# A change to a kernel

A Trainium2 kernel in Tile. Each change is traced through the code before it is run; then its result is given, and at the end why.

## The inputs

From the reference program:

~~~python
D_MODEL = 2048
BATCH = 1
SEQ = 1024
DEPTH = 1
DEC_BATCH = 8
DEC_SEQ = 8
PAST_LEN = 4096
PAGE_SIZE = 128
D_MIX = D_MODEL
HEAD_DIM_A = 64
D_A = (3 * D_MIX) // 8
H_A = D_A // HEAD_DIM_A
D_B = D_MIX // 4
G_B = 4
C_B = D_B // G_B
CHUNK_B = 128
D_C = D_MIX - D_A - D_B
DH_C = 128
H_C = D_C // DH_C
CHUNK_C = 128
CONV_W = 4
PATTERNS = ((128, 1), (512, 4), (2048, 16))
WIN_MAX = 2048
BLK_A = 128
N_BUCKETS = 32
MAX_DIST = 2048
EPS = 1e-6
_SIZES = (D_A, D_A, D_A, D_A, D_B, D_B, D_B, 2 * D_C, D_C, D_C, D_C, H_C, H_C)
D_IN = sum(_SIZES)
SPLIT_IDX = tuple(int(s) for s in np.cumsum(_SIZES)[:-1])
kernel_name = 'hybrid_dilated_gmlp_mlstm_decoder_step'
_first_inputs = setup_inputs
_narrow_inputs = setup_inputs
~~~

The reference program's inputs, by name, type and shape:

~~~text
x_prompt: float32 [1, 1024, 2048]
x_sample: float32 [8, 8, 2048]
c_prompt: float32 [1, 2048]
c_sample: float32 [8, 2048]
cache_k_win: float32 [1, 8, 2048, 12, 64]
cache_v_win: float32 [1, 8, 2048, 12, 64]
state_conv: float32 [1, 8, 3, 1536]
state_C: float32 [1, 8, 6, 128, 128]
state_n: float32 [1, 8, 6, 128]
state_m: float32 [1, 8, 6]
rel_bias: float32 [32, 12]
norm_g: float32 [1, 2048]
ada_w: float32 [1, 2048, 6144]
ada_b: float32 [1, 6144]
w_in: float32 [1, 2048, 8460]
qn_g: float32 [1, 64]
kn_g: float32 [1, 64]
sgu_g: float32 [1, 512]
sgu_w: float32 [1, 4, 128, 128]
sgu_b: float32 [1, 4, 128]
conv_w: float32 [1, 4, 1536]
conv_b: float32 [1, 1536]
f_bias: float32 [1, 6]
i_bias: float32 [1, 6]
hn_g: float32 [1, 768]
w_out: float32 [1, 2048, 2048]
~~~

## The kernel

This version passes the check below. Parts that the changes do not touch are left out, as marked.

~~~python
import math
from collections import deque
from contextlib import ExitStack
import numpy as np
import concourse.bass as bass
import concourse.tile as tile
from concourse import mybir
FT = mybir.dt.float32
FR = mybir.dt.float32r
I32 = mybir.dt.int32
AF = mybir.ActivationFunctionType
OP = mybir.AluOpType
AX = mybir.AxisListType
D = 2048
NPR = 1024
NB = 8
NT = 8
NSM = NB * NT
TOK = NPR + NSM
CH = ((0, 384), (384, 384), (768, 320))
BLK = ((0, 128, 256), (0, 128, 256), (0, 128, 192))
KT = 16
HA, HC, GB = 12, 6, 4
EPS = 1e-6
NEG = -1.0e30
LB = 1376
CSC = 128 ** -0.5
def _tiles():
    t = [("vb", g) for g in range(GB)]
    t += [("va", 0), ("va", 1), ("va", 4), ("va", 5)]
    for h in range(HC):
        t += [("vc", h), ("oc", h), ("zc", h), ("qc", h), ("kc", h)]
    t += [("va", 2), ("va", 3), ("ka", 0), ("ka", 1), ("qa", 0), ("qa", 1)]
    for g in range(GB):
        t += [("ub", g), ("zb", g)]
    t += [("ka", 2), ("ka", 3), ("qa", 2), ("qa", 3)]
    t += [("ka", 4), ("ka", 5), ("qa", 4), ("qa", 5)]
    t += [("za", p) for p in range(6)]
    return t
TILES = _tiles()
_OFF = {}
_o = 0
for _n, _w in (("qa", 768), ("ka", 768), ("va", 768), ("za", 768), ("ub", 512), ("vb", 512), ("zb", 512),
               ("qc", 768), ("kc", 768), ("vc", 768), ("oc", 768), ("zc", 768), ("ic", 6), ("fc", 6)):
    _OFF[_n] = _o
    _o += _w
_FIELDS = (
    ("ident", 128), ("cmask", 128), ("bcmask", 64), ("bc01", 64), ("bm01", 8), ("half", 32), ("ones", 1),
    ("gif", 38), ("mA", 8), ("mN", 16), ("adab", 48), ("ng", 16), ("qg", 1), ("kg", 1), ("sg", 4),
    ("convw", 48), ("convb", 12), ("hng", 6), ("ifb", 1), ("n0", 48), ("m0", 8), ("rel", 12),
)
FO = {}
_o = 0
for _n, _w in _FIELDS:
    FO[_n] = (_o, _w)
    _o += _w
NCST = _o
class Weights:
    def __init__(self, nc, pool, jobs):
        self.nc, self.pool, self.jobs = nc, pool, jobs
        self.raw, self.parts = {}, {}
        self.nd = self.ns = self.n = 0
    def dma_to(self, j):
        while self.nd <= min(j, len(self.jobs) - 1):
            src, nk = self.jobs[self.nd]
            t = self.pool.tile([128, 512], FT, tag="wraw", name="wraw", bufs=4)
            d = t[:, :nk * 128]
            self.nc.sync.dma_start(d.rearrange("p (j c) -> p j c", j=2) if len(src.shape) == 3 else d, src)
            self.raw[self.nd] = t
            self.nd += 1
    def split_to(self, j):
        while self.ns <= min(j, len(self.jobs) - 1):
            self.dma_to(self.ns)
            n = self.jobs[self.ns][1] * 128
            raw = self.raw.pop(self.ns)
            wh = self.pool.tile([128, 512], FR, tag="wh", name="wh", bufs=4)
            wl = self.pool.tile([128, 512], FR, tag="wl", name="wl", bufs=4)
            self.nc.scalar.copy(wh[:, :n], raw[:, :n])
            self.nc.gpsimd.tensor_tensor(wl[:, :n], raw[:, :n], wh[:, :n].bitcast(FT), op=OP.subtract)
            self.parts[self.ns] = (wh, wl)
            self.ns += 1
    def get(self, ahead=True):
        j = self.n
        self.n += 1
        if ahead:
            self.split_to(j + 2)
            self.dma_to(j + 5)
        return self.parts.pop(j)
def body(tc, I, O):
    nc = tc.nc
    V, S, T, G, SP = nc.vector, nc.scalar, nc.tensor, nc.gpsimd, nc.sync
    stack = ExitStack()
    PS = bass.MemoryType.PSUM
    def pool(name, st=None, **kw):
        return (st or stack).enter_context(tc.tile_pool(name=name, **kw))
    cp = pool("consts", bufs=1)
    wp = pool("weights", bufs=1)
    up = pool("slots", bufs=33)
    ph1 = ExitStack()
    mm = pool("mm", ph1, bufs=4, space=PS)
    ev = pool("ev", ph1, bufs=1)
    bgs = ExitStack()
    bgp = pool("bgp", bgs, bufs=1, space=PS)
    def slot(name, dt=FT):
        return up.tile([128, TOK], dt, tag="s", name=name)
    def et(name="e"):
        return ev.tile([128, 388], FT, tag="e", name=name, bufs=7)
    def bank(name="bg"):
        return bgp.tile([128, 512], FT, tag="bg", name=name, bufs=4)
    skew = tc.dram_tile([HA, 128, LB], FT, name="skew")
    vbD = tc.dram_tile([GB, 128, TOK], FT, name="vbD")
    qD = tc.dram_tile([6, 128, NPR], FT, name="qD")
    zD = tc.dram_tile([6, 128, TOK], FT, name="zD")
    yD = tc.dram_tile([KT, 128, TOK], FT, name="yD")
    ngD = tc.dram_tile([HC, TOK], FT, name="ngD")
    wcD = tc.dram_tile([HC, 16], FT, name="wcD")
    oD = tc.dram_tile([KT, 128, TOK], FT, name="oD")
    def dap(t, off, ap):
        return bass.AP(tensor=t.tensor, offset=t.offset + off, ap=ap)
    hp, lp, stores = deque(), deque(), deque()
    state = {"acc": 0.0, "rate": 1.0}
    def later(f, n=3):
        stores.append([n, f])
    def step(q):
        while q:
            try:
                next(q[0])
                return True
            except StopIteration:
                q.popleft()
        return False
    def age():
        for s in stores:
            s[0] -= 1
        while stores and stores[0][0] <= 0:
            stores.popleft()[1]()
    def drain(q):
        while step(q):
            age()
    def tick():
        age()
        step(hp)
        state["acc"] += state["rate"]
        while state["acc"] >= 1.0:
            state["acc"] -= 1.0
            step(lp)
    def weave(*gens):
        gens = deque(gens)
        while gens:
            g = gens.popleft()
            try:
                next(g)
                gens.append(g)
                yield
            except StopIteration:
                pass
    def flush():
        while stores:
            stores.popleft()[1]()
    cst = cp.tile([128, NCST], FT, name="cst")
    SP.dma_start(cst, I["cst"])
    def C(name, a=None, b=None, rows=128, r0=0):
        o, w = FO[name]
        a = 0 if a is None else a
        b = w if b is None else b
        return cst[r0:r0 + rows, o + a:o + b]
    ident = C("ident")
    def rsqrt(out, a, p, shape, tag):
        t = ev.tile([128, 32], FT, tag="rs", name="rs", bufs=2)
        n = int(np.prod(shape[1:]))
        t = t[:p, :n]
        if len(shape) == 3:
            t = t.rearrange("p (a b) -> p a b", a=shape[1])
        V.tensor_scalar(out.bitcast(I32), a.bitcast(I32), -0.5, 1597463007.0, op0=OP.mult, op1=OP.add)
        for _ in range(4):
            V.tensor_tensor(t, out, out, op=OP.mult)
            V.scalar_tensor_tensor(t, t, -0.5, a, op0=OP.mult, op1=OP.mult)
            V.scalar_tensor_tensor(out, t, 1.5, out, op0=OP.add, op1=OP.mult)
    NST = 4
    win, wout = I["win"], I["wout"]
    def wsrc(t, i, k0, nk):
        return t[i, :, k0 * 128:(k0 + nk) * 128]
    jobs = []
    for g in range(8):
        for j in range(0, NST, 2):
            jobs.append((win[j:j + 2, :, 256 * g:256 * g + 256].rearrange("j p c -> p j c"), 4))
    for j in range(NST, len(TILES)):
        for q in range(4):
            jobs.append((wsrc(win, j, 4 * q, 4), 4))
    KA = list(range(10, 16)) + list(range(6, 10))
    KB = list(range(6))
    for dm in range(KT):
        jobs += [(wsrc(wout, dm, k0, nk), nk) for k0, nk in ((10, 4), (14, 2), (6, 4))]
    for dm in range(KT):
        jobs += [(wsrc(wout, dm, k0, nk), nk) for k0, nk in ((0, 4), (4, 2))]
    W = Weights(nc, wp, jobs)
    def products(ps, n, wh, wl, rows, t0, first, last):
        for i, (rh, rl) in enumerate(rows):
            a = slice(i * 128, (i + 1) * 128)
            T.matmul(ps[:, :n], wh[:, a], rh[:, t0:t0 + n], start=first and i == 0, stop=False)
            T.matmul(ps[:, :n], wh[:, a], rl[:, t0:t0 + n], start=False, stop=False)
            T.matmul(ps[:, :n], wl[:, a], rh[:, t0:t0 + n], start=False, stop=last and i == len(rows) - 1)
    ND9 = 9
    gate = cp.tile([128, KT, ND9], FT, name="gate")
    sel = cp.tile([96, 128], FR, name="sel")
    knew = cp.tile([128, 2, 2, NSM], FT, name="knew")
    qg8 = cp.tile([128, 1], FT, name="qg8")
    V.tensor_scalar(qg8, C("qg"), 0.125, None, op0=OP.mult)
    t = et("sel")
    SP.dma_start(t[:96, :128], I["sel"][:96])
    V.tensor_copy(sel, t[:96, :128])
    st0 = ExitStack()
    s0 = pool("start", st0, bufs=1)
    def big(name, p=128):
        return s0.tile([p, TOK], FT, tag="big", name=name, bufs=5)
    def token_sums(ps, sq, first, last):
        for c, (t0, n) in enumerate(CH):
            T.matmul(ps[32 * c:32 * c + 32, :n], C("ones").to_broadcast([128, 32]), sq[:, t0:t0 + n], start=first,
                     stop=last, skip_group_check=True)
    def token_rsqrt(ps, n, out, wait):
        t = et("ts")
        S.copy(t[0:64, :384], ps[0:64, :384])
        S.copy(t[64:96, :320], ps[64:96, :320])
        yield
        ps = bank("tr")
        for j in range(2):
            T.transpose(ps[:, 96 * j:96 * j + 96], t[:96, 128 * j:128 * j + 128], ident[:96, :96])
        T.transpose(ps[:, 192:256], t[:64, 256:384], ident[:64, :64])
        T.transpose(ps[:, 256:288], t[64:96, 192:320], ident[64:96, 64:96])
        ss, rs = et("ss")[:, 0:9], et("rs9")[:, 0:9]
        V.tensor_scalar(ss.rearrange("p (c j) -> p j c", c=3), ps[:, :288].rearrange("p (j c x) -> p j c x", j=3, c=3)[:, :, :, 0],
                        1.0 / n, EPS, op0=OP.mult, op1=OP.add)
        rsqrt(rs, ss, 128, (128, 9), "r")
        for _ in range(wait):
            yield
        for c, (t0, n) in enumerate(CH):
            ps = bank("rb")
            for j, o in enumerate(BLK[c]):
                T.transpose(ps[:, o:o + 128], rs[:, 3 * c + j:3 * c + j + 1].to_broadcast([128, 128]), ident)
            S.copy(out[:, t0:t0 + n], ps[:, :n])
            yield
    csp = s0.tile([128, KT, 32], FT, name="csp")
    G.memset(csp, 0.0)
    c9 = csp[:, :, 0:ND9]
    ctt = et("ctt")[:, :KT * ND9].rearrange("p (k r) -> p k r", k=KT)
    SP.dma_start(c9, I["cT"])
    S.activation(ctt, c9, AF.Tanh, scale=0.5)
    V.tensor_scalar(c9, c9, 0.5, None, op0=OP.mult)
    V.scalar_tensor_tensor(c9, ctt, 1.0, c9, op0=OP.add, op1=OP.mult)
    xs = [slot("x") for _ in range(KT)]
    def x_dma(c):
        t0, n = CH[c]
        for k in range(KT):
            SP.dma_start(xs[k][:, t0:t0 + n], I["xT"][k][:, t0:t0 + n])
    adr = deque()
    ada_n, ada_max = [0], [8]
    def ada_dma(n):
        while ada_n[0] < min(n, ada_max[0]):
            g, i = divmod(ada_n[0], 8)
            t = s0.tile([128, 2, 512], FT, tag="ad", name="ad", bufs=4)
            SP.dma_start(t, I["adaw"][g, :, 1024 * i:1024 * i + 1024].rearrange("p (k c) -> p k c", k=2))
            adr.append(t)
            ada_n[0] += 1
    used = [0]
    def ada_set(ps, s_):
        ada_dma(used[0] + 4)
        for i in range(2):
            t = adr.popleft()
            for r in range(2):
                j = 2 * i + r
                T.matmul(ps[32 * j:32 * j + 32, :], csp[:, 4 * s_ + j, :], t[:, r, :], start=(s_ == 0), stop=(s_ == 3),
                         skip_group_check=True)
        used[0] += 2
    def ada_sum(ps):
        t = [et("at")[:, :256] for _ in range(2)]
        for i in range(2):
            S.copy(t[i], ps[:, 256 * i:256 * i + 256])
        return t
    def ada_turn(t):
        ps = bank("at")
        for r in range(4):
            T.transpose(ps[:, 128 * r:128 * r + 128], t[r // 2][:, 128 * (r % 2):128 * (r % 2) + 128], ident)
        s = ev.tile([128, 4, ND9], FT, tag="ads", name="ads", bufs=2)
        V.tensor_reduce(s, ps.rearrange("p (r q x) -> p r x q", r=4, q=4)[:, :, 0:ND9, :], axis=AX.X, op=OP.add)
        return s
    rbc = s0.tile([128, TOK], FT, tag="big", name="rbc", bufs=5)
    st = {}
    def sums(c, q):
        t0, n = CH[c]
        if q == 0:
            st[c] = bank("st")
        for j in range(4):
            x = xs[4 * q + j][:, t0:t0 + n]
            sq = slot("sq")[:, :n]
            if j % 2 and c == 0:
                V.tensor_tensor(sq, x, x, op=OP.mult)
            elif j == 3:
                G.tensor_tensor(sq, x, x, op=OP.mult)
            else:
                S.activation(sq, x, AF.Square)
            T.matmul(st[c][32 * j:32 * j + 32, :n], C("ones").to_broadcast([128, 32]), sq, start=(q == 0),
                     stop=(q == 3), skip_group_check=True)
    def root(c):
        t0, n = CH[c]
        t = et("ts")
        S.copy(t[:, :n], st[c][:, :n])
        ps = bank("tr")
        for j, o in enumerate(BLK[c]):
            T.transpose(ps[:, 128 * j:128 * j + 128], t[:, o:o + 128], ident)
        ss, rs = et("ss")[:, 0:3], et("rs3")[:, 0:3]
        V.tensor_reduce(ss, ps[:, :384].rearrange("p (j q x) -> p j x q", j=3, q=4)[:, :, 0, :], axis=AX.X, op=OP.add)
        V.tensor_scalar(ss, ss, 1.0 / D, EPS, op0=OP.mult, op1=OP.add)
        rsqrt(rs, ss, 128, (128, 3), "r")
        yield
        ps = bank("rb")
        for j, o in enumerate(BLK[c]):
            T.transpose(ps[:, o:o + 128], rs[:, j:j + 1].to_broadcast([128, 128]), ident)
        S.copy(rbc[:, t0:t0 + n], ps[:, :n])
        for k in range(6):
            scaled(k, G if k > 1 else V, slice(t0, t0 + n))
    hH, hL = [], []
    def scaled(k, eng, a=slice(0, TOK)):
        eng.tensor_tensor(xs[k][:, a], xs[k][:, a], rbc[:, a], op=OP.mult)
    def modulation(g, ads):
        md = ev.tile([128, 2, 2, ND9], FT, tag="md", name="md", bufs=2)
        k = 2 * g
        a4 = ads.rearrange("p (k s) r -> p k s r", k=2)
        V.tensor_tensor(md[:, :, 0, :], a4[:, :, 0, :], C("adab", k, k + 2)[:, :, None].to_broadcast([128, 2, ND9]), op=OP.add)
        V.tensor_tensor(md[:, :, 1, :], a4[:, :, 1, :], C("adab", KT + k, KT + k + 2)[:, :, None].to_broadcast([128, 2, ND9]),
                        op=OP.add)
        V.scalar_tensor_tensor(md[:, :, 1, :], md[:, :, 1, :], 1.0, C("ng", k, k + 2)[:, :, None].to_broadcast([128, 2, ND9]),
                               op0=OP.add, op1=OP.mult)
        return [md[:, 0], md[:, 1]]
    def modulate(k, md, t0=0, t1=TOK):
        x = xs[k]
        if t0 == 0:
            hH.append(slot("hH", FR))
        H = hH[k]
        V.tensor_scalar(x[:, t0:min(t1, NPR)], x[:, t0:min(t1, NPR)], md[:, 1, 0:1], md[:, 0, 0:1], op0=OP.mult,
                        op1=OP.add)
        if t1 == TOK:
            x3 = x[:, NPR:].rearrange("p (b t) -> p b t", b=NB)
            V.tensor_tensor(x3, x3, md[:, 1, 1:9][:, :, None].to_broadcast([128, NB, NT]), op=OP.mult)
            V.tensor_tensor(x3, x3, md[:, 0, 1:9][:, :, None].to_broadcast([128, NB, NT]), op=OP.add)
        S.copy(H[:, t0:t1], x[:, t0:t1])
    def modulate_low(k, t0=0, t1=TOK):
        if t0 == 0:
            hL.append(slot("hL", FR))
        V.tensor_tensor(hL[k][:, t0:t1], xs[k][:, t0:t1], hH[k][:, t0:t1].bitcast(FT), op=OP.subtract)
    def ada_group(g):
        ps = bank("ad")
        for s_ in range(4):
            ada_set(ps, s_)
            if s_ < 3:
                yield
        t = ada_sum(ps)
        yield
        ads = ada_turn(t)
        if g < 2:
            md01.extend(modulation(g, ads))
        elif g < 8:
            md = modulation(g, ads)
            for k in range(2):
                modulate(2 * g + k, md[k])
                yield
            modulate_low(2 * g)
            yield
            modulate_low(2 * g + 1)
        else:
            k = 4 * (g - 8)
            for r in range(4):
                V.tensor_scalar(gate[:, k + r, :], ads[:, r, :],
                                C("adab", 2 * KT + k + r, 2 * KT + k + r + 1), None, op0=OP.add)
        yield
    def bias_vectors():
        for _ in range(8):
            yield
        while hp:
            yield
        for i in range(4):
            a = slice(i * 344, (i + 1) * 344)
            oh, ca, r = et("oh"), et("ca"), et("r")
            SP.dma_start(oh[:32, :344], I["onehot"][:, a])
            SP.dma_start(ca[:HA, :344], I["cadd"][:, a])
            for _ in range(7):
                yield
            ps = bank("bv")
            T.matmul(ps[:HA, :344], C("rel", rows=32), oh[:32, :344], start=True, stop=True)
            V.tensor_tensor(r[:HA, :344], ps[:HA, :344], ca[:HA, :344], op=OP.add)
            SP.dma_start(skew[:, :, a], r[:HA, None, :344].to_broadcast([HA, 128, 344]))
            yield
    def big(name, p=128):
        return s0.tile([p, TOK], FT, tag="big", name=name, bufs=5)
    ifw = []
    def gate_weights():
        raw = s0.tile([128, 1024], FT, tag="ad", name="ifr", bufs=4)
        SP.dma_start(raw[:, :512], I["wif"])
        w = s0.tile([128, KT, 2, 32], FR, tag="ad", name="ifw", bufs=4)
        r3 = raw[:, :512].rearrange("p (k c) -> p k c", k=KT)
        S.copy(w[:, :, 0, :], r3)
        V.tensor_tensor(w[:, :, 1, :], r3, w[:, :, 0, :].bitcast(FT), op=OP.subtract)
        ifw.append(w)
    accs = [big(f"acc{j}") for j in range(NST)]
    groups = [ada_group(g) for g in range(8)]
    md01 = []
    roots = [root(c) for c in range(3)]
    def start_product(j, c, ws, ks):
        t0, n = CH[c]
        ps = mm.tile([128, 512], FT, tag="mm", name="mm")
        o = 256 * (j % 2)
        for i, (wh, wl) in enumerate(ws):
            rows = [(hH[k], hL[k]) for k in ks[2 * i:2 * i + 2]]
            products(ps, n, wh[j // 2][:, o:o + 256], wl[j // 2][:, o:o + 256], rows, t0, i == 0, i == len(ws) - 1)
        a = accs[j][:, t0:t0 + n]
        if ks[0] == 0:
            V.tensor_copy(a, ps[:, :n])
        else:
            V.tensor_tensor(a, a, ps[:, :n], op=OP.add)
    def part(ks, t0, t1):
        for k in ks:
            modulate(k, md01[k], t0, t1)
        for k in ks:
            modulate_low(k, t0, t1)
    def weights():
        return tuple(zip(*(W.get(False) for _ in range(2))))
    x_dma(0)
    ada_dma(4)
    for q in range(4):
        sums(0, q)
    next(roots[0])
    next(groups[0])
    next(groups[0])
    next(roots[0], None)
    next(groups[0])
    next(groups[0])
    W.dma_to(1)
    x_dma(1)
    ada_max[0] = 16
    ada_dma(12)
    W.split_to(1)
    sums(1, 0)
    sums(1, 1)
    next(groups[0])
    part((0, 1), 0, 384)
    w0 = weights()
    start_product(0, 0, [w0], (0, 1))
    sums(1, 2)
    start_product(1, 0, [w0], (0, 1))
    start_product(2, 0, [w0], (0, 1))
    sums(1, 3)
    next(roots[1])
    start_product(3, 0, [w0], (0, 1))
    next(groups[1])
    next(roots[1], None)
    next(groups[1])
    W.dma_to(3)
    x_dma(2)
    ada_max[0] = 12 * 8
    ada_dma(20)
    part((0, 1), 384, 768)
    W.split_to(3)
    w1 = weights()
    for j in range(NST):
        start_product(j, 1, [w0], (0, 1))
        if j > 1:
            next(groups[1])
    next(groups[1])
    part((2, 3), 0, 768)
    for c in range(2):
        for j in range(NST):
            if j % 2:
                sums(2, 2 * c + j // 2)
            start_product(j, c, [w1], (2, 3))
    next(roots[2])
    next(groups[2])
    next(roots[2], None)
    part((0, 1, 2, 3), 768, TOK)
    next(groups[2])
    for j in range(NST):
        start_product(j, 2, [w0, w1], (0, 1, 2, 3))
        if j % 2:
            W.split_to(4 + j // 2)
        if j > 1:
            next(groups[2])
    for _ in range(4):
        next(groups[2])
    AT2 = {1: (1,), 3: (1,), 5: (1,), 7: (1,), 8: (1,), 9: (1, 2), 10: (1,), 11: (1, 2)}
    AT = {0: (1,), 3: (1,), 5: (1,), 6: (1,), 7: (1, 2), 8: (1,), 10: (2,)}
    for g in range(2, 8):
        u = 0
        for jj in range(2):
            wh, wl = W.get()
            for jt in range(2):
                j = 2 * jj + jt
                a = slice(256 * jt, 256 * jt + 256)
                for c, (t0, n) in enumerate(CH):
                    ps = mm.tile([128, 512], FT, tag="mm", name="mm")
                    products(ps, n, wh[:, a], wl[:, a], [(hH[k], hL[k]) for k in (2 * g, 2 * g + 1)], t0, True, True)
                    V.tensor_tensor(accs[j][:, t0:t0 + n], accs[j][:, t0:t0 + n], ps[:, :n], op=OP.add)
                    for d in (AT if g > 2 else AT2).get(u, ()):
                        if g + d < 8:
                            next(groups[g + d])
                    if u in (1, 4) and 2 * g + 4 + u // 4 < KT:
                        scaled(2 * g + 4 + u // 4, G)
                    if g == 6 and u == 11:
                        gate_weights()
                    age()
                    u += 1
                if g == 7:
                    later(lambda j=j: SP.dma_start(vbD[j], accs[j]), 2)
    def ada_gates():
        for g in range(8, 12):
            yield from ada_group(g)
    def column(j, handler, during=None):
        ps = [None] * 3
        for q in range(4):
            wh, wl = W.get()
            for c, (t0, n) in enumerate(CH):
                if q == 0:
                    ps[c] = mm.tile([128, 512], FT, tag="mm", name="mm")
                products(ps[c], n, wh, wl, [(hH[k], hL[k]) for k in range(4 * q, 4 * q + 4)], t0, q == 0, q == 3)
                if q == 3:
                    handler(c, ps[c], t0, n)
                tick()
            if during is not None:
                during(q)
    col = {x: i for i, x in enumerate(TILES)}
    nat = cp.tile([128, 9, 4, HC], FT, name="nat")
    wcb = cp.tile([128, HC, 16], FT, name="wcb")
    s_m = cp.tile([HC, NB], FT, name="smt")
    p_m = cp.tile([HC, 1], FT, name="pmt")
    ift = []
    def gate_column():
        ift.append(big("ift"))
        R, w = ift[0], ifw[0]
        for c, (t0, n) in enumerate(CH):
            ps = mm.tile([128, 512], FT, tag="mm", name="mm")
            for k in range(KT):
                T.matmul(ps[0:64, :n], w[:, k].rearrange("p s c -> p (s c)"), hH[k][:, t0:t0 + n], start=(k == 0),
                         stop=False, skip_group_check=True)
                T.matmul(ps[0:32, :n], w[:, k, 0, :], hL[k][:, t0:t0 + n], start=False, stop=(k == KT - 1),
                         skip_group_check=True)
            S.copy(R[0:64, t0:t0 + n], ps[0:64, :n])
    def gates_prep():
        R = ift[0]
        for c, (t0, n) in enumerate(CH):
            ps = bank("if")
            T.matmul(ps[:38, :n], C("gif", rows=64), R[0:64, t0:t0 + n], start=True, stop=True)
            S.copy(R[:38, t0:t0 + n], ps[:38, :n])
            yield
        ig, lf, t2, bh = (big(x, HC) for x in ("ig", "lf", "t2", "bh"))
        mt = slot("mt")[:HC]
        m9 = s0.tile([HC, 3, NB, 9], FT, name="m9")
        mp = s0.tile([HC, 3, 16], FT, name="mp")
        S.activation(ig, R[0:HC, :], AF.Identity, bias=C("ifb", rows=HC))
        S.activation(lf, R[32:32 + HC, :], AF.Identity, bias=C("ifb", rows=HC, r0=32))
        S.activation(t2, lf, AF.Abs)
        S.activation(t2, t2, AF.Exp, scale=-1.0)
        V.tensor_scalar(t2, t2, 1.0, None, op0=OP.add)
        S.activation(t2, t2, AF.Ln)
        yield
        V.scalar_tensor_tensor(lf, lf, 0.0, t2, op0=OP.min, op1=OP.subtract)
        G.memset(t2, 1.0)
        G.memset(t2[:, :NPR].rearrange("p (c t) -> p c t", t=128)[:, :, 0:1], 0.0)
        G.memset(t2[:, NPR:].rearrange("p (c t) -> p c t", t=NT)[:, :, 0:1], 0.0)
        V.tensor_tensor_scan(bh, t2, lf, 0.0, op0=OP.mult, op1=OP.add)
        yield
        V.tensor_tensor_scan(mt[:, :NPR], lf[:, :NPR], ig[:, :NPR], 0.0, op0=OP.add, op1=OP.max)
        V.memset(m9[:, 0, :, 0:1], NEG)
        V.tensor_copy(m9[:, 0, :, 1:], lf[:, NPR:].rearrange("p (b t) -> p b t", b=NB))
        V.tensor_copy(m9[:, 1, :, 0:1], C("m0", rows=HC)[:, :, None])
        V.tensor_copy(m9[:, 1, :, 1:], ig[:, NPR:].rearrange("p (b t) -> p b t", b=NB))
        V.tensor_tensor_scan(m9[:, 2].rearrange("p b t -> p (b t)"), m9[:, 0].rearrange("p b t -> p (b t)"),
                             m9[:, 1].rearrange("p b t -> p (b t)"), 0.0, op0=OP.add, op1=OP.max)
        V.tensor_copy(mt[:, NPR:].rearrange("p (b t) -> p b t", b=NB), m9[:, 2, :, 1:])
        V.tensor_copy(p_m, mt[:, NPR - 1:NPR])
        V.tensor_copy(s_m[:, :, None], m9[:, 2, :, 8:9])
        yield
        V.memset(mp[:, 0, 0:1], 0.0)
        V.tensor_copy(mp[:, 0, 1:8], mt[:, :NPR].rearrange("p (c t) -> p c t", t=128)[:, 0:7, 127])
        V.tensor_copy(mp[:, 0, 8:], C("m0", rows=HC))
        ng = lf
        V.tensor_tensor(ng, bh, mt, op=OP.subtract)
        V.tensor_copy(mp[:, 1, 0:8], ng[:, :NPR].rearrange("p (c t) -> p c t", t=128)[:, :, 127])
        V.tensor_copy(mp[:, 1, 8:], ng[:, NPR:].rearrange("p (c t) -> p c t", t=NT)[:, :, 7])
        V.tensor_tensor(mp[:, 2], mp[:, 0], mp[:, 1], op=OP.add)
        S.activation(mp[:, 2], mp[:, 2], AF.Exp)
        SP.dma_start(ngD, ng)
        SP.dma_start(wcD, mp[:, 2])
        yield
        SP.dma_start(wcb, dap(wcD, 0, [[0, 128], [16, HC], [1, 16]]))
        G.memset(R, 0.0)
        V.tensor_tensor(R[0:HC], ig, bh, op=OP.subtract)
        for view, k, sl in ((slice(0, NPR), 128, slice(0, 8)), (slice(NPR, TOK), NT, slice(8, 16))):
            def v3(x):
                return x[:, view].rearrange("p (c t) -> p c t", t=k)
            sh = [HC, 8, k]
            V.tensor_tensor(v3(t2), v3(R[0:HC]), mp[:, 1, sl][:, :, None].to_broadcast(sh), op=OP.add)
            V.tensor_tensor(v3(bh), v3(ng), mp[:, 0, sl][:, :, None].to_broadcast(sh), op=OP.add)
        yield
        S.activation(R[32:32 + HC], t2, AF.Exp)
        S.activation(R[64:64 + HC], bh, AF.Exp)
        S.activation(R[96:96 + HC], mt, AF.Exp, scale=-1.0)
        V.memset(nat, 1.0)
        yield
        for b0, nb in ((0, 4), (4, 4)):
            ps = bank("nt")
            for b in range(nb):
                T.transpose(ps[:, b * 128:(b + 1) * 128], R[:, (b0 + b) * 128:(b0 + b + 1) * 128], ident)
            V.tensor_copy(nat[:, b0:b0 + nb],
                          ps[:, :].rearrange("p (b q r) -> p b q r", b=4, q=4)[:, :, :, 0:HC])
            yield
        ps = bank("nt")
        T.transpose(ps[:NSM, 0:128], R[:, NPR:], ident)
        V.tensor_copy(nat[:NSM, 8], ps[:NSM, 0:128].rearrange("p (q r) -> p q r", q=4)[:, :, 0:HC])
        V.tensor_scalar(nat[:, :, 1], nat[:, :, 1], CSC, None, op0=OP.mult)
        later(lambda: (SP.dma_start(O["p_m"], p_m), SP.dma_start(O["s_m"], s_m)))
        yield
    def h_va(p):
        def nat_v(c, t, n):
            yield
            ps = bank("vn")
            for j in range((n + 127) // 128):
                w = min(128, n - 128 * j)
                T.transpose(ps[:w, 128 * j:128 * j + 128], t[:, 128 * j:128 * j + w], ident)
            o = et("vo")
            yield
            full = n // 128
            S.copy(o[:, :128 * full], ps[:, :128 * full])
            r0 = CH[c][0]
            later(lambda: SP.dma_start(
                O["p_v"][r0:r0 + 128 * full, 128 * p:128 * p + 128].rearrange("(j t) d -> t j d", t=128),
                o[:, :128 * full].rearrange("t (j d) -> t j d", d=128)))
            if n % 128:
                S.copy(o[:NSM, 128 * full:128 * full + 128], ps[:NSM, 128 * full:128 * full + 128])
                later(lambda: SP.dma_start(O["s_v"][:, 128 * p:128 * p + 128], o[:NSM, 128 * full:128 * full + 128]))
            yield
        def f(c, ps, t0, n):
            while len(hp) > 1:
                step(hp)
            t = et("va")
            S.copy(t[:, :n], ps[:, :n])
            hp.append(nat_v(c, t, n))
        return f
    gate_column()
    lp.append(weave(gates_prep(), ada_gates()))
    state["rate"] = 1.0
    for p in (0, 1, 4, 5):
        column(col["va", p], h_va(p))
    drain(lp)
    flush()
    st0.close()
    def rms(cc, g, emit):
        yield
        ps = bank("rq")
        for c, (t0, n) in enumerate(CH):
            T.matmul(ps[32 * c:32 * c + 32, :n], C("half"), cc[c][1][:, :n], start=True, stop=True, skip_group_check=True)
        a = cc[0][1]
        V.tensor_scalar(a[0:64, :384], ps[0:64, :384], 1.0 / 64, EPS, op0=OP.mult, op1=OP.add)
        V.tensor_scalar(a[64:96, :320], ps[64:96, :320], 1.0 / 64, EPS, op0=OP.mult, op1=OP.add)
        V.memset(a[64:96, 320:384], 1.0)
        y, t = et("y")[:96, :384], et("t")[:96, :384]
        a = a[:96, :384]
        V.tensor_scalar(y.bitcast(I32), a.bitcast(I32), -0.5, 1597463007.0, op0=OP.mult, op1=OP.add)
        for i in range(3):
            if i < 2:
                yield
            V.tensor_tensor(t, y, y, op=OP.mult)
            V.scalar_tensor_tensor(t, t, -0.5, a, op0=OP.mult, op1=OP.mult)
            V.scalar_tensor_tensor(y, t, 1.5, y, op0=OP.add, op1=OP.mult)
        yh, yl = (ev.tile([128, 388], FR, tag="e", name=x, bufs=7)[:96, :384] for x in ("yh", "yl"))
        yield
        S.copy(yh, y)
        yield
        V.tensor_tensor(yl, y, yh.bitcast(FT), op=OP.subtract)
        yield
        for c, (t0, n) in enumerate(CH):
# ... lines 678 to 703 left out
        def f(c, ps, t0, n):
            if c == 0:
                drain(hp)
            raw, sq = et("raw"), et("sq")
            S.copy(raw[:, :n], ps[:, :n])
            S.activation(sq[:, :n], ps[:, :n], AF.Square)
            cc.append((raw, sq))
            if c == 2:
                hp.append(rms(cc, C("kg") if isk else qg8, emit))
# ... lines 713 to 715 left out
    cw = mp_.tile([128, 12, 4], FT, name="cw")
    cb = mp_.tile([128, 12], FT, name="cb")
    V.tensor_scalar(cw, C("convw").rearrange("p (a b) -> p a b", a=12), 0.5, None, op0=OP.mult)
    V.tensor_scalar(cb, C("convb"), 0.5, None, op0=OP.mult)
    hg4 = mp_.tile([128, HC], FT, name="hg4")
    V.tensor_scalar(hg4, C("hng"), 0.25, None, op0=OP.mult)
    sconv = mp_.tile([128, 12, NB, 3], FT, name="sconv")
    SP.dma_start(sconv, I["sconv"])
    pcv = mp_.tile([128, 12, 3], FT, name="pcv")
    scv = mp_.tile([128, 12, NB, 3], FT, name="scv")
    pnt = mp_.tile([128, HC], FT, name="pnt")
    snt = mp_.tile([128, HC, NB], FT, name="snt")
    mt_ = {}
    def mtile(name, bufs):
        return mp_.tile([128, TOK], FT, tag=name, name=name, bufs=bufs)
    def h_v(h):
        def f(c, ps, t0, n):
            if c == 0:
                mt_["v", h] = mtile("vT", 2)
            S.copy(mt_["v", h][:, t0:t0 + n], ps[:, :n])
        return f
    def h_o(h):
        def f(c, ps, t0, n):
            if c == 0:
                mt_["g", h] = mtile("gT", 2)
            g = mt_["g", h][:, t0:t0 + n]
            S.activation(g, ps[:, :n], AF.Tanh, scale=0.5)
            G.tensor_scalar(g, g, 1.0, None, op0=OP.add)
        return f
    def h_z(h):
        def f(c, ps, t0, n):
            g = mt_["g", h][:, t0:t0 + n]
            t = et("tz")
            S.activation(t[:, :n], ps[:, :n], AF.Tanh, scale=0.5)
            V.scalar_tensor_tensor(t[:, :n], t[:, :n], 1.0, ps[:, :n], op0=OP.add, op1=OP.mult)
            G.tensor_tensor(g, g, t[:, :n], op=OP.mult)
        return f
    def h_qk(h, isk):
        m = h + HC * isk
        keep = {}
        def f(c, ps, t0, n):
# ... lines 757 to 760 left out
            R = et("R")
# ... lines 762 to 767 left out
            if c == 2:
                Rs = ev.tile([128, NB, 11], FT, tag="Rs", name="Rs", bufs=1)
# ... lines 770 to 786 left out
    def small(name, shape, bufs=2):
        return mp_.tile(shape, FT, tag=name, name=name, bufs=bufs)
    def mlstm(h):
        vT, gT, qT, kT = (mt_.pop((x, h)) for x in "vgqk")
        for _ in range(3):
# ... lines 792 to 795 left out
        for i in range(2):
            c0.append(mp_.tile([128, 4, 129], FT, tag="c0", name="c0", bufs=2))
# ... lines 798 to 810 left out
        def first(c, p):
            a = slice(128 * c, 128 * c + p)
            b1 = bank("b1")
            T.matmul(b1[:p, 0:p], kT[:, a], qT[:, a], start=True, stop=True)
            T.transpose(b1[:p, 128:256], kT[:, a], ident)
            T.transpose(b1[:p, 256:384], vT[:, a], ident)
            return b1
        def second(c, p, b1):
            E = small("E", [128, 128])
            kw = small("kw", [128, 128])
            vn = small("vn", [128, 129])
            a = slice(128 * c, 128 * c + p)
            S.activation(E[:p, :p], ngm[:p, a], AF.Exp, bias=nat[:p, c, 0, h:h + 1])
            V.memset(vn[:p, 128:129], 1.0)
            V.tensor_copy(vn[:p, :128], b1[:p, 256:384])
            S.activation(kw[:p], b1[:p, 128:256], AF.Copy, scale=nat[:p, c, 1, h:h + 1])
            V.scalar_tensor_tensor(E[:p, :p], b1[:p, 0:p], CSC, E[:p, :p], op0=OP.mult, op1=OP.mult)
            return E, kw, vn
        def collect(nd, c, p, b3, tmp):
            if tmp is None:
                V.tensor_copy(nd, b3[:p, 0:128])
                V.tensor_copy(den[:p, c:c + 1], b3[:p, 128:129])
            else:
                V.tensor_tensor(nd, b3[:p, 0:128], tmp[:p, 0:128], op=OP.add)
                V.tensor_tensor(den[:p, c:c + 1], b3[:p, 128:129], tmp[:p, 128:129], op=OP.add)
            S.activation(b3[:p, 0:128], nd, AF.Square, accum_out=ssq[:p, c:c + 1])
# ... lines 837 to 955 left out
    wT = gp.tile([128, GB, 128], FT, name="wT")
    wTs = gp.tile([NSM, GB, NSM], FT, name="wTs")
    bbc = gp.tile([128, GB, 128], FT, name="bbc")
# ... lines 959 to 962 left out
    def gt(name):
        return gp.tile([128, TOK], FT, tag="g", name=name, bufs=7)
    def sgu():
        G.affine_select(wT, wT, pattern=[[0, GB], [1, 128]], compare_op=OP.is_ge, fill=0.0, base=0,
                        channel_multiplier=-1)
# ... lines 968 to 972 left out
        for _ in range(6):
# ... lines 974 to 986 left out
        for g in range(GB):
            vn = gt("vnat")
            vs = gp.tile([NSM, 128], FT, tag="vs", name="vs", bufs=2)
# ... lines 990 to 1016 left out
    def h_ub(g):
        def f(c, ps, t0, n):
            while g not in ms:
                step(lp)
            m = ms[g][:, t0:t0 + n]
            V.scalar_tensor_tensor(m, ps[:, :n], 0.5, m, op0=OP.mult, op1=OP.mult)
        return f
    def h_zb(g):
        def f(c, ps, t0, n):
            m = ms[g][:, t0:t0 + n]
            t = et("tz")
            S.activation(t[:, :n], ps[:, :n], AF.Tanh, scale=0.5)
            V.scalar_tensor_tensor(t[:, :n], t[:, :n], 1.0, ps[:, :n], op0=OP.add, op1=OP.mult)
            G.tensor_tensor(m, m, t[:, :n], op=OP.mult)
            if c == 2:
                later(lambda: SP.dma_start(yD[6 + g], ms.pop(g)))
        return f
# ... lines 1034 to 1048 left out
    SW = 1288
    kv = [(x, qd, hf, i) for qd in range(3) for hf in range(2) for x in ("ck", "cv") for i in range(5)]
    kvq, kvn = deque(), [0, 0]
    def kv_dma(n):
        while kvn[0] < min(n, len(kv)):
            x, qd, hf, i = kv[kvn[0]]
            t = ap_.tile([128, 4, 512], FT, tag="k", name="kv", bufs=3)
            SP.dma_start(t, I[x][qd, hf, i].rearrange("p (b c) -> p b c", b=4))
            kvq.append(t)
            kvn[0] += 1
    def kv_get():
        kvn[1] += 1
        kv_dma(kvn[1] + 2)
        return kvq.popleft()
    def sample(qd):
        while hp:
            yield
        bt = ap_.tile([128, SW], FT, tag="bt", name="bt", bufs=1)
        bA = ap_.tile([128, 96], FT, tag="bA", name="bA", bufs=1)
        vn = ap_.tile([NSM, 256], FT, tag="vn", name="vn", bufs=1)
# ... lines 1069 to 1076 left out
        for _ in range(4 if qd else 8):
# ... lines 1078 to 1080 left out
        for hf in range(2):
            sm = ap_.tile([128, SW], FT, tag="sm", name="sm", bufs=1)
            mx = ap_.tile([128, 6], FT, tag="mx", name="mx", bufs=2)
# ... lines 1084 to 1110 left out
            s64 = ap_.tile([128, NSM], FT, tag="s64", name="s64", bufs=1)
# ... lines 1112 to 1115 left out
            def turn(j):
                ps = bank("sT")
                pt = ap_.tile([128, 256], FT, tag="pt", name="pt", bufs=3)
                if j == 5:
                    T.transpose(ps[:NSM, 0:128], s64, ident)
                    S.copy(pt[:NSM, :128], ps[:NSM, :128])
                else:
                    for x in range(2):
                        T.transpose(ps[:, 128 * x:128 * x + 128], sm[:, 256 * j + 128 * x:256 * j + 128 * x + 128],
                                    ident)
                    S.copy(pt, ps[:, :256])
                return pt
# ... lines 1128 to 1145 left out
            ost = ap_.tile([128, 256], FT, tag="ost", name="ost", bufs=1)
# ... lines 1147 to 1151 left out
            ob = ap_.tile([128, 2, 4, NT], FT, tag="ob", name="ob", bufs=1)
# ... lines 1153 to 1161 left out
    def h_za(p):
        def f(c, ps, t0, n):
            t = et("tz")
            S.activation(t[:, :n], ps[:, :n], AF.Tanh, scale=0.5)
            V.scalar_tensor_tensor(t[:, :n], t[:, :n], 1.0, ps[:, :n], op0=OP.add, op1=OP.mult)
            later(lambda: SP.dma_start(zD[p, :, t0:t0 + n], t[:, :n]), 1)
        return f
# ... lines 1169 to 1177 left out
    def fetch_y(k):
        raws[k] = slot("yraw")
        SP.dma_start(raws[k], yD[k])
        if k < 6:
            zs[k] = tp.tile([128, NSM], FT, tag="zs", name="zs", bufs=2)
            SP.dma_start(zs[k], zD[k, :, NPR:])
    def load_y(k, eng=V):
        raw = raws.pop(k)
        if k < 6:
            V.scalar_tensor_tensor(raw[:, NPR:], raw[:, NPR:], 0.5, zs.pop(k), op0=OP.mult, op1=OP.mult)
        yH[k], yL[k] = slot("yH", FR), slot("yL", FR)
        S.copy(yH[k], raw)
        eng.tensor_tensor(yL[k], raw, yH[k].bitcast(FT), op=OP.subtract)
    def swap(q):
        if q < 3:
            for k in KA[(0, 0, 3)[q]:(0, 3, 7)[q]]:
                load_y(k)
            for k in KA[(0, 3, 7)[q]:(3, 7, 10)[q]]:
                fetch_y(k)
    def swap_last():
        for k in KA[7:]:
            yield
            load_y(k)
# ... lines 1201 to 1213 left out
    NKB = NPR // 128
    def prep(hd):
        E = G if hd else V
# ... lines 1217 to 1224 left out
        e["bt"] = tp.tile([128, 1152], FT, tag="bt", name="btab", bufs=2)
# ... lines 1226 to 1229 left out
        for _ in range(1 if hd else 3):
# ... lines 1231 to 1252 left out
    def at(d, order, f):
        due.append((clk[0] + d, order, f))
    def scores(e, m):
        P = []
        for r in range(2):
# ... lines 1258 to 1260 left out
            s = tp.tile([128, 256 * (m + 1)], FT, tag=f"P{m}", name="P", bufs=2)
            mx = tp.tile([128, 6], FT, tag="mx", name="mx", bufs=6)
            np_ = 0
            for k0 in range(0, nk, 512):
                w = min(512, nk - k0)
                wide = max(w, 256)
                ps = aps.tile([128, 512], FT, tag="a", name="s", bufs=5)
# ... lines 1268 to 1277 left out
            def expo(s=s, mx=mx, nk=nk):
                S.activation(s[:, :nk], s[:, :nk], AF.Exp, bias=mx[:, 2:3], accum_out=mx[:, 3:4])
            def norm(s=s, mx=mx, nk=nk, r=r):
                V.reciprocal(mx[:, 4:5], mx[:, 3:4])
                if r:
                    V.tensor_scalar(s[:, :nk], s[:, :nk], mx[:, 4:5], None, op0=OP.mult)
                else:
                    S.activation(s[:, :nk], s[:, :nk], AF.Copy, scale=mx[:, 4:5])
# ... lines 1286 to 1291 left out
    def turn(e, m, P, po, j):
        pt = aps.tile([128, 512], FT, tag="a", name="pt", bufs=5)
        pH = tp.tile([128, 512], FR, tag="pH", name="pH", bufs=3)
        pL = tp.tile([128, 512], FR, tag="pL", name="pL", bufs=3)
# ... lines 1296 to 1308 left out
    def values(e, m, po, j, pH, pL):
# ... lines 1310 to 1316 left out
        if j == m:
            t = tp.tile([64, 256], FT, tag="t", name="t", bufs=2)
            S.copy(t, po[0][64:128, :256])
            def out():
                V.tensor_tensor(t, po[0][0:64, :256], t, op=OP.add)
                q0 = 256 * m
                V.scalar_tensor_tensor(t, t, 0.5, e["z"][0:64, q0:q0 + 256], op0=OP.mult, op1=OP.mult)
                later(lambda: SP.dma_start(yD[e["p"], 64 * e["i"]:64 * e["i"] + 64, q0:q0 + 256], t), 2)
            at(0, 2, out)
    def all_scores(e):
        for hd in range(HA):
            pg = prep(hd + 1) if hd + 1 < HA else loads(KB[:3])
            nxt = None
            for m in range(4):
                g = scores(e, m)
                while True:
                    try:
                        next(g)
                    except StopIteration as x:
                        P = x.value
# ... lines 1337 to 1352 left out
    def attention():
        e = yield from prep(0)
        for _ in range(5):
            yield
        scoring = all_scores(e)
        while scoring is not None or tq or vq or due:
            if vq and vq[0][0] <= clk[0]:
                e, m, po, j, pH, pL = vq.popleft()[1]
                if j == 0:
                    po.append(aps.tile([128, 512], FT, tag="a", name="o", bufs=5))
# ... lines 1363 to 1379 left out
    def loads(ks):
        for j, k in enumerate(ks):
            for m in ks[:2] if j == 0 else ks[j + 1:j + 2]:
                fetch_y(m)
            yield
            yield
            load_y(k, G)
    def residual(x, c, ps, t0, n, dm):
        npr = n if c < 2 else n - NSM
        V.scalar_tensor_tensor(x[:, t0:t0 + npr], ps[:, :npr], gate[:, dm, 0:1], x[:, t0:t0 + npr],
                               op0=OP.mult, op1=OP.add)
        if c == 2:
            u = tp.tile([128, NB, NT], FT, tag="u", name="u", bufs=1)
            V.tensor_tensor(u, ps[:, npr:n].rearrange("p (b t) -> p b t", b=NB),
                            gate[:, dm, 1:9][:, :, None].to_broadcast([128, NB, NT]), op=OP.mult)
            x3 = x[:, NPR:].rearrange("p (b t) -> p b t", b=NB)
            V.tensor_tensor(x3, x3, u, op=OP.add)
    def project(pieces, src, dst):
        for dm in range(KT):
            x = tp.tile([128, TOK], FT, tag="x", name="xo", bufs=2)
            SP.dma_start(x, src[dm])
            ps = [None] * 3
            for q, (k0, nk) in enumerate(pieces):
                wh, wl = W.get()
                last = q == len(pieces) - 1
                for c, (t0, n) in enumerate(CH):
                    if q == 0:
                        ps[c] = mm.tile([128, 512], FT, tag="mm", name="mm")
# ... lines 1408 to 1427 left out
_INS = ("x_prompt x_sample c_prompt c_sample cache_k_win cache_v_win state_conv state_C state_n state_m rel_bias "
# ... lines 1429 to 1433 left out
    def bucket(x):
        df = np.maximum(x, 1).astype(f)
        large = 16 + (np.log(df / f(16)) / math.log(2048 / 16) * 16).astype(np.int32)
        return np.where(x < 16, x, np.minimum(large, 31))
# ... lines 1438 to 1464 left out
def kernel(**inputs):
# ... lines 1466 to 1471 left out
    def cols(a, n):
        return a.reshape(n, 128).T
    def rows(a):
        o = np.zeros((128, a.shape[1]), f)
        o[:a.shape[0]] = a
        return o
# ... lines 1478 to 1500 left out
    def by_tile(w, n):
        return cc(w.reshape(KT, 128, n, 128).transpose(2, 1, 0, 3).reshape(n, 128, D))
# ... lines 1503 to 1542 left out
    ins = {k: nc.dram_tensor("in_" + k, a.shape, mybir.dt.from_np(a.dtype), kind="ExternalInput").ap()
           for k, a in arrays.items()}
    ous = {k: nc.dram_tensor("out_" + k, s, FT, kind="ExternalOutput").ap() for k, s in outs.items()}
# ... lines 1546 to 1569 left out
~~~

## The check

Each version is built for the chip and then run in the instruction-level simulator with its race detector on. The run must end, and the outputs must be finite and agree with the reference within bounds. A version can fail by a data race, a semaphore race, a deadlock, NaN or inf, wrong values, a read of memory that it has not written, or a refusal by the build. The simulator fills memory that was never written with NaN and refuses most reads of bytes that still belong to an earlier tile. Tile gives a tile its slot at its first write; tiles of one tag take their slots in the order in which the code first writes them, while other ready work may be reordered; a deadlock over slots is found when the kernel is built.

## Change 1, to the kernel above

~~~diff
--- before.py
+++ after.py
@@ -172,7 +172,7 @@
         if len(shape) == 3:
             t = t.rearrange("p (a b) -> p a b", a=shape[1])
         V.tensor_scalar(out.bitcast(I32), a.bitcast(I32), -0.5, 1597463007.0, op0=OP.mult, op1=OP.add)
-        for _ in range(4):
+        for _ in range(3):
             V.tensor_tensor(t, out, out, op=OP.mult)
             V.scalar_tensor_tensor(t, t, -0.5, a, op0=OP.mult, op1=OP.mult)
             V.scalar_tensor_tensor(out, t, 1.5, out, op0=OP.add, op1=OP.mult)
@@ -438,31 +438,28 @@
     ada_max[0] = 16
     ada_dma(12)
     W.split_to(1)
-    sums(1, 0)
-    sums(1, 1)
     next(groups[0])
     part((0, 1), 0, 384)
     w0 = weights()
-    start_product(0, 0, [w0], (0, 1))
-    sums(1, 2)
-    start_product(1, 0, [w0], (0, 1))
-    start_product(2, 0, [w0], (0, 1))
+    for j in range(NST):
+        start_product(j, 0, [w0], (0, 1))
+        if j:
+            sums(1, j - 1)
     sums(1, 3)
     next(roots[1])
-    start_product(3, 0, [w0], (0, 1))
     next(groups[1])
     next(roots[1], None)
     next(groups[1])
+    part((0, 1), 384, 768)
     W.dma_to(3)
     x_dma(2)
     ada_max[0] = 12 * 8
     ada_dma(20)
-    part((0, 1), 384, 768)
     W.split_to(3)
     w1 = weights()
     for j in range(NST):
         start_product(j, 1, [w0], (0, 1))
-        if j > 1:
+        if j in (0, 3):
             next(groups[1])
     next(groups[1])
     part((2, 3), 0, 768)
@@ -474,6 +471,8 @@
     next(roots[2])
     next(groups[2])
     next(roots[2], None)
+    scaled(6, G)
+    scaled(7, G)
     part((0, 1, 2, 3), 768, TOK)
     next(groups[2])
     for j in range(NST):
~~~

### Trace

1. The hunks in diff order.
 - `rsqrt`: Newton trips go from 4 to 3, in tile `rs` and the caller's `out`.
 - Start section, chunk 0: `sums(1, 0..2)` move behind `start_product(1..3, 0, ...)`, and `sums(1, 3)` follows. This touches `bg` bank `st[1]`, `s` slots for `sq`, and `mm` banks.
 - `start_product(3, 0)` now precedes `next(roots[1])`.
 - `part((0, 1), 384, 768)` moves ahead of `W.dma_to(3)`, `x_dma(2)` and `ada_dma(20)`.
 - In the chunk-1 loop, the `groups[1]` steps move from j = 2, 3 to j = 0, 3.
 - `scaled(6, G)` and `scaled(7, G)` are added after `roots[2]` ends, over `xs[6]`, `xs[7]` and `rbc`, columns 0:1088.

2. Are three Newton trips enough? The seed comes from bit arithmetic with constant 1597463007 and has a relative error near 3.4e-2. Each trip maps e to about 1.5e². That gives about 1.7e-3, then 4.5e-6, then 3e-11, which is below fp32 rounding. The Vector engine computes in fp32, so the seed's integer of about 1e9 is rounded by at most some 64 units in 2^23, far below the seed error. The relative error does not depend on the size of `a`. The fourth trip only repeated rounding noise, so no value moves noticeably.

3. Does the statistic of chunk 1 stay complete? The new calls run as follows.
 - j=0: product only.
 - j=1: `sums(1, 0)` makes `st[1] = bank("st")` and issues with start=True in quadrants 0, 32, 64 and 96.
 - j=2: `sums(1, 1)`. j=3: `sums(1, 2)`.
 - After the loop: `sums(1, 3)` with stop=True.
 Each quadrant sees exactly one start and four matmuls. Product matmuls between them write `mm` banks, so by the PSUM page of the Trainium skill their first-matmul clear covers only their own bank and quadrants. `next(roots[1])` reads `st[1][:, :384]` after all four. The sum is whole.

4. Could `sums(1, ...)` now read x after it was changed? `part((0, 1), 0, 384)` runs first now, but it modulates columns 0:384, while `sums(1, q)` reads 384:768. The scaling of 384:768 is in the second half of `roots[1]`, reached by `next(roots[1], None)` after `sums(1, 3)`. The raw values are still the ones squared.

5. Does `next(groups[0])` before any `sums(1, ...)` lack something? It is the fifth step: `ada_turn(t)` uses one `bg` bank and fills `md01[0:2]`. `part((0, 1), 0, 384)` then uses `md01[0]`, `md01[1]` and columns 0:384 of `xs[0]` and `xs[1]`, already scaled by the finished `roots[0]`. Weights 0 and 1 were split by `W.split_to(1)`, so `weights()` pops existing parts. hH and hL for 0 and 1 are appended there, before `start_product(0, 0, ...)`.

6. Can a `bg` or `e` slot wait form a cycle? There are 4 `bg` banks. In sequence they are at(0), st[1], tr(1), ad(1), rb(1), with ad(1) held across rb(1). st[1] is freed by the copy in `root`, and tr(1) by the reduce. At most two or three are live. The `e` tiles of `root` (`ts`, `ss`, `rs3`) make three. `ada_sum` adds two at j=3, after rb(1) has been read, so seven suffice. `mm` has 4 banks, each evacuated by its own copy or add. No earlier release depends on a later first write.

7. Do the `s` slots suffice? 16 `xs`, 2 `hH` and 2 `hL` leave 13 of 33 for `sq` tiles, each released by its one matmul. That matmul needs only a bank for `st[1]`, and by step 6 one is free. Before, the first `sq` tiles came ahead of hH; now they come after, with the same upper count. No cycle.

8. Is chunk 1 of `part` legal in its new place? `part((0, 1), 384, 768)` follows both `roots[1]` steps, whose end writes `rbc[:, 384:768]` and scales xs 0..5. With t0=384, `modulate` appends nothing and uses existing `hH[k]`. The first chunk-1 product comes after it. It issues no DMA, so the SP order is unchanged.

9. Do the adaw tiles still arrive? Two `groups[1]` steps precede `ada_dma(20)`, so used=12 and tiles up to 13 have been requested. `ada_dma(20)` then requests 14..19. With 4 `ad` slots, 12..15 fit once 8..11 are read by sets 0 and 1. Tiles 16 and 17 wait for 12 and 13, read by set 2 at j=0. Set 2 needs no DMA behind tile 16, because W raw 2 and 3 and all of `x_dma(2)` precede it in SP order. Set 3 at j=3 reads 14 and 15, which frees the rest.

10. Does `groups[1]` reach its modulation? Steps: 1 and 2 around `roots[1]`, 3 at j=0, 4 (`ada_sum`) at j=3, and 5 after the loop, which extends `md01` to four entries. `part((2, 3), 0, 768)` indexes `md01[2]` and `md01[3]`. The count is five before and after.

11. Are xs 6 and 7 now scaled twice? `root` loops `for k in range(6)`. The main loop scales `2 * g + 4 + u // 4`: g=2 gives 8 and 9, g=5 gives 14 and 15, and g=6 is stopped by `< KT`. Indices 6 and 7 occur in neither place. The earlier version therefore left those two tiles without the norm factor, which for inputs of near-unit rms over 2048 channels is off by a percent or two and could stay inside the bounds. After the change each of 0..15 is scaled exactly once, which is the intended arithmetic.

12. Is the timing of that scaling sound? Raw xs 6 and 7 are read for chunk 2 by `sums(2, 1)`, inside the c loop before `next(roots[2])`. `rbc` is complete to column 1088 after `next(roots[2], None)`, covering 0:384, 384:768 and 768:1088. `groups[3]` modulates 6 and 7 only in the g=2 loop, later. Tile orders the accesses on the same tile.

13. Is the new operand form legal? Pool multiplies two fp32 SBUF tensors, [128, 1088], in place with equal patterns. No PSUM is involved, and each Q7 core reads its own 16 partitions, so the GPSIMD page's cross-core warning does not apply. No new tile is allocated.

14. Weighing. The reorderings keep all counts and slot waits, three trips converge, and the added scaling fills a gap. The riskiest new access is `scaled(6, G)` overwriting raw x. It is closed by `sums(2, ...)` standing before `next(roots[2])`, and by the main loop starting its scaling at index 8. The omitted parts can call `rsqrt` at most, where step 2 holds equally. The forecast is a pass.

Verdict before the run: it passes the check (chance of passing: 95 in 100).

### Result

The version passed the check.

## Why change 1 passed

A near version read memory that it had not written, or went out of bounds:

~~~text
RuntimeError: Attempt to read data for sbuf tensor rbc_121 (id: 30) accessed memory that's partially uninitialized
~~~

From that version to this one:

~~~diff
--- before.py
+++ after.py
@@ -464,6 +464,4 @@
     next(groups[1])
     part((2, 3), 0, 768)
-    scaled(6, G)
-    scaled(7, G)
     for c in range(2):
         for j in range(NST):
@@ -474,4 +472,6 @@
     next(groups[2])
     next(roots[2], None)
+    scaled(6, G)
+    scaled(7, G)
     part((0, 1, 2, 3), 768, TOK)
     next(groups[2])
~~~

`scaled(6, G)` uses the default `a=slice(0, TOK)`, so it multiplies all 1088 columns of `xs[6]` by `rbc`; `scaled(7, G)` does the same for `xs[7]`. `rbc` is filled chunk by chunk, by `S.copy(rbc[:, t0:t0 + n], ps[:, :n])` after the `yield` in `root`. Columns 0:384 and 384:768 come from the first two roots, and 768:1088 only from `next(roots[2], None)`. The new calls stand directly after that line, so every column read has a writer.

The near version put them after `part((2, 3), 0, 768)`, ahead of both steps of `roots[2]`. There 320 of the 1088 columns of `rbc` were unwritten, which is the "partially uninitialized" tensor in the message. The check's own rule decides this: a version can fail by a read of memory that it has not written, as here.

The early place had a second fault that the run did not reach (not run): `sums(2, 1)` squares `xs[4]` to `xs[7]`, so it would have taken scaled values for tiles 6 and 7. In the passing version all `sums(2, ...)` calls come first.

The scaling still precedes its users, since `groups[3]` modulates tiles 6 and 7 in the `g == 2` loop. It also repeats nothing: `root` scales 0 to 5, and the main loop starts at 8.

On a chip. No chip run of this version is shown, and a pass in the simulator leaves that open.

The trace in hindsight. The forecast was right. Step 12 decided it: `rbc` is complete to column 1088 only after `next(roots[2], None)`, and the raw tiles are squared before that. Step 11 adds that tiles 6 and 7 are scaled nowhere else; the recount gives 0 to 5 in `root` and 8 to 15 in the main loop. Step 14 ranks the overwrite of raw x as the riskiest access, while the near run failed on the read of `rbc`, which step 12 had closed. The result agrees with steps 2, 6, 7 and 9 on three Newton trips and on the slot and DMA order.

To carry over. When a full-width operation is added over a tile that is filled in column chunks, find the generator step that writes the last chunk and check that it, and every reader of the old values, comes before the new call.
